# A change to a kernel

A Trainium2 kernel in raw Bass for eight cores. Each change is traced through the code before it is run; then its result is given, and at the end why.

## The inputs

From the reference program:

~~~python
D_MODEL = 1024
BATCH = 16
SEQ = 256
DEPTH = 2
DEC_BATCH = 8
DEC_SEQ = 1024
PAST_LEN = 256
GRID_W = 64
POOL_WINDOWS = (2, 4, 8, 16)
N_POOL_GROUPS = len(POOL_WINDOWS)
POOL_WIDTH = D_MODEL // 4
POOL_GROUP = POOL_WIDTH // N_POOL_GROUPS
ATTN_WIDTH = D_MODEL // 2
N_HEADS = 4
V_DIM = ATTN_WIDTH // N_HEADS
QK_DIM = V_DIM // 2
Q_BLOCK = 128
ROPE_BASE = 10000.0
ROPE_AXIS_DIM = QK_DIM // 2
CHUNK = 128
SGU_WIDTH = D_MODEL // 4
SGU_GROUPS = 4
SGU_GROUP_DIM = SGU_WIDTH // SGU_GROUPS
QK_WIDTH = N_HEADS * 2 * QK_DIM
IN_WIDTH = POOL_WIDTH + 2 * QK_WIDTH + ATTN_WIDTH + 2 * SGU_WIDTH
MIX_WIDTH = POOL_WIDTH + ATTN_WIDTH + SGU_WIDTH
SPLITS = (POOL_WIDTH, POOL_WIDTH + QK_WIDTH, POOL_WIDTH + 2 * QK_WIDTH,
          POOL_WIDTH + 2 * QK_WIDTH + ATTN_WIDTH)
D_FF = -(-8 * D_MODEL // (3 * 256)) * 256
N_MOD = 6
EPS = 1e-6
def setup_inputs(seed: int = 0) -> dict:
    key = jax.random.key(seed)
    ks = jax.random.split(key, 32)
    f32 = jnp.float32
    nrm = lambda k, shape, s: (jax.random.normal(k, shape, f32) * s)
    gain = lambda k, shape: 1.0 + 0.02 * jax.random.normal(k, shape, f32)
    return {
        "x_prompt": nrm(ks[0], (BATCH, SEQ, D_MODEL), 1.0),
        "x_sample": nrm(ks[1], (DEC_BATCH, DEC_SEQ, D_MODEL), 1.0),
        "cache_k": nrm(ks[2], (DEC_BATCH, DEPTH, PAST_LEN, N_HEADS, 2 * QK_DIM), 1.0),
        "cache_v": nrm(ks[3], (DEC_BATCH, DEPTH, PAST_LEN, N_HEADS, V_DIM), 1.0),
        "c": nrm(ks[4], (DEC_BATCH, D_MODEL), 1.0),
        "c_ctx": nrm(ks[5], (D_MODEL,), 1.0),
        "norm1_g": gain(ks[6], (DEPTH, D_MODEL)),
        "w_ada": nrm(ks[7], (DEPTH, D_MODEL, N_MOD * D_MODEL), 0.5 * D_MODEL ** -0.5),
        "b_ada": nrm(ks[8], (DEPTH, N_MOD * D_MODEL), 0.02),
        "w_in": nrm(ks[9], (DEPTH, D_MODEL, IN_WIDTH), D_MODEL ** -0.5),
        "w_pool": nrm(ks[10], (DEPTH, N_POOL_GROUPS, POOL_GROUP, POOL_GROUP), POOL_GROUP ** -0.5),
        "pool_scale": gain(ks[11], (DEPTH, POOL_WIDTH)),
        "lam_q1": nrm(ks[12], (DEPTH, QK_DIM), 0.1),
        "lam_k1": nrm(ks[13], (DEPTH, QK_DIM), 0.1),
        "lam_q2": nrm(ks[14], (DEPTH, QK_DIM), 0.1),
        "lam_k2": nrm(ks[15], (DEPTH, QK_DIM), 0.1),
        "subln_g": gain(ks[16], (DEPTH, V_DIM)),
        "sgu_norm_g": gain(ks[17], (DEPTH, SGU_WIDTH)),
        "w_sgu": nrm(ks[18], (DEPTH, SGU_GROUPS, CHUNK, CHUNK), CHUNK ** -0.5),
        "b_sgu": nrm(ks[19], (DEPTH, SGU_GROUPS, CHUNK), 0.02),
        "w_out": nrm(ks[20], (DEPTH, MIX_WIDTH, D_MODEL), MIX_WIDTH ** -0.5),
        "norm2_g": gain(ks[21], (DEPTH, D_MODEL)),
        "w_ffn_in": nrm(ks[22], (DEPTH, D_MODEL, 2 * D_FF), D_MODEL ** -0.5),
        "w_ffn_out": nrm(ks[23], (DEPTH, D_FF, D_MODEL), D_FF ** -0.5),
        "final_g": gain(ks[24], (D_MODEL,)),
    }
~~~

## The kernel

This version passes the check below. Parts that the changes do not touch are left out, as marked.

~~~python
import math
import numpy as np
import concourse.bass as bass
import concourse.mybir as mybir
from concourse.bass_utils import run_bass_kernel_spmd
F32 = mybir.dt.float32
BF16 = mybir.dt.bfloat16
AF = mybir.ActivationFunctionType
ALU = mybir.AluOpType
AX = mybir.AxisListType
D = 1024
NTOK = 1536
# ... lines 13 to 25 left out
class Count:
# ... lines 27 to 32 left out
    def up(self, key):
        self.n += self.step
        self.seen[key] = self.n
        return self.sem, self.step
    def at(self, key):
        return self.sem, (1 if self.plan is None else self.plan[key])
    def now(self):
        return self.sem, self.n
class Psum:
# ... lines 42 to 51 left out
    def take(self, key, *banks):
        assert key not in self.bank_of, key
        before = []
        for b in banks:
            o = self.owner[b]
            if o is not None and o not in before:
# ... lines 58 to 61 left out
        return [self.emptied(o) for o in before]
    def bank(self, key):
        return self.bank_of[key]
# ... lines 65 to 74 left out
    def emptied(self, key):
        return self.emptysem[self.bank_of[key]], (1 if self.plan is None else self.plan[key])
# ... lines 77 to 84 left out
def build(plan):
# ... lines 86 to 141 left out
    RSTD = sb("RSTD", [128, 512], F32)
    STG = sb("STG", [128, 2, 1024], F32)
    POOLED = sb("POOLED", [128, 2, NTOK], BF16)
    TMPF = sb("TMPF", [128, 4, 512], F32)
# ... lines 146 to 153 left out
    A_QT, A_KT, A_VT, A_UT = 0, 12288, 26624, 41184
# ... lines 155 to 157 left out
    def aview(off, nbytes, dt):
        v = ARENA[:, off // 2:(off + nbytes) // 2]
        if dt is F32:
            v = v.bitcast(F32)
        return v
    QT = aview(A_QT, 12288, BF16).rearrange("p (h n) -> p h n", h=4)
    KT = aview(A_KT, 14336, BF16).rearrange("p (h n) -> p h n", h=4)
    VT = aview(A_VT, 14560, BF16).rearrange("p (c h n) -> p c h n", c=14, h=4)
    UT = aview(A_UT, 6144, BF16).rearrange("p (j n) -> p j n", j=2)
    PP = aview(A_SH, 2 * PADW * 4, F32).rearrange("p (j n) -> p j n", j=2)
# ... lines 168 to 171 left out
    SQB = (SQ0[:, 0:512], SQ0[:, 512:1024], SQ1[:, 0:512], SQ1[:, 512:1024])
# ... lines 173 to 177 left out
    psum = Psum(nc, plan)
    counts = {}
    def count(name, step=1):
        counts[name] = Count(nc, name, plan, step)
        return counts[name]
# ... lines 183 to 187 left out
    const_pool = count("const_pool", 16)
    memset_done = count("memset_done")
    dve_hy = count("dve_hy")
    dve_y = count("dve_y")
    dve_v = count("dve_v")
    ring_in = [count(f"ring_in{i}", 16) for i in range(RING_SLOTS)]
    y_out = count("y_out", 16)
    stg_out = [count(f"stg_out{i}", 16) for i in range(2)]
    cv_in = [count(f"cv_in{i}", 16) for i in range(2)]
    pad_zero = count("pad_zero")
    ada_first = [count(f"ada_first{j}", 16) for j in range(4, 8)]
    ada_in = [count(f"ada_in{i}", 16) for i in range(4)]
    v_ones = count("v_ones")
    act_sct = count("act_sct")
    act_lam = count("act_lam")
    act_sq = count("act_sq")
    act_rstd = count("act_rstd")
    act_hy = count("act_hy")
    act_ln = count("act_ln")
    act_sgu = count("act_sgu")
    act_nb = count("act_nb")
    act_rz = count("act_rz")
    pe_sq = count("pe_sq")
    pe_pv = count("pe_pv")
    pe_nb = count("pe_nb")
    pe_piece = count("pe_piece")
    dve_lam = count("dve_lam")
# ... lines 215 to 221 stand in the diff
    dve_vn = count("dve_vn")
    dve_sgu = count("dve_sgu")
    dve_o = count("dve_o")
    dve_acc = count("dve_acc")
    tile = lambda t: slice(t * 512, (t + 1) * 512)
    cond_of = (0, 1, 1)
    kcol_of_tile = (1280, 256, 768)
    def modap(l, i, k, c):
        return MOD[:, l, i * 8 + k, c:c + 1]
    FO_PARTS = ((0, 8), (8, 8), (16, 6))
    pieces = []
    def piece(key, src, nk=8):
        pieces.append((key, src, nk))
    W_IN_ORDER = (8, 0, 5, 6, 7, 3, 1, 4, 2)
    for j in range(4):
        piece(("ada", 0, j), w_ada[0, j])
    for l in range(2):
        for i in W_IN_ORDER:
            piece(("in", l, i), w_in[l, i])
        if l == 0:
            for j in range(8, 24):
                piece(("ada", 0, j), w_ada[0, j])
        for pc in range(4):
            piece(("out", l, pc), w_out[l, pc])
        for jp in range(11):
            piece(("gate", l, jp), w_fi[l, jp])
            piece(("up", l, jp), w_fi[l, 11 + jp])
# ... lines 249 to 269 left out
    def ada1_home(j):
        i = j % 4
        if i < 2:
            return STG[:, i, :].bitcast(BF16)
        return POOLED[:].rearrange("p j n -> p (j n)")[:, 0:2048] if i == 2 else aview(NFF * NTOK * 2, 4096, BF16)
    def normed(l, w, t, k):
        if (l, w, t) == (0, 1, 0) and k >= 4:
            return aview(A_VT, 8192, F32).rearrange("p (i n) -> p i n", i=4)[:, k - 4, :]
        return TMPF[:, normed_slot(l, w, t, k), :]
# ... lines 279 to 287 left out
    def rstd(tag, t):
        if tag == NF and t >= 2:
            return STG[:, 1, 256 * t:256 * t + 256]
        return (RSTD[:], STG[:, 0, 512:1024], STG[:, 1, 512:1024])[t]
    SQ_BEFORE = (24 + 26 + 24, 24 + 26 + 24 + 21 + 26 + 24)
    QK_ORDER = (3, 1, 4, 2)
    ROTATED = [(l, i, half, t) for l in range(2) for i in QK_ORDER for half in range(2) for t in (1, 2)]
    rope_no = {key: n for n, key in enumerate(ROTATED)}
    BOUND_PARTS = [("k", None, None)] + [(kind, hh, t) for kind in "kq" for hh in range(2) for t in range(NT)]
    def bound_columns(kind, hh, t):
        if hh is None:
# ... lines 299 to 310 left out
    STEPS = [(U, kc) for U in UNITS for kc in range(U["nkc"])]
    UNIT_END = {g: U for g, (U, kc) in enumerate(STEPS) if kc == U["nkc"] - 1}
# ... lines 313 to 315 left out
    for g, (U, kc) in enumerate(STEPS):
        if kc == 0 and g > 0:
# ... lines 318 to 320 left out
    for g, (U, kc) in enumerate(STEPS):
# ... lines 322 to 338 left out
    T = lambda i: TMPF[:, i, :]
    OS = TMPF[:].rearrange("p b n -> p (b n)").rearrange("p (i c n) -> p i c n", i=2, c=8)
    def pe_program(e):
        state = {"fb": 0, "set": 0, "sq": 0}
        def ada(l, j, bank):
# ... lines 344 to 356 left out
            for w in psum.take(key, bank):
                e.wait_ge(*w)
            for k in range(8):
                for a in range(2):
                    r0 = 64 * a + 32 * (k % 2)
                    ins = e.matmul(PS[r0:r0 + 32, bank, 0:PIECE], SCT[:, k, :], slots[a][:, k, :], start=(k < 2), stop=(k >= 6),
                                   tile_position=(0, r0))
            ins.then_inc(*psum.fill(key))
        def ada_turn(l, j, bank):
            key = ("adaT", l, j)
            for w in psum.take(key, bank):
                e.wait_ge(*w)
            e.wait_ge(*psum.emptied(("ada", l, j)))
            for i in range(2):
                ins = e.matmul(PS[:, bank, 4 * i:4 * i + 4], MROW[:, i * 128:(i + 1) * 128], SEL[:], start=True, stop=True)
# ... lines 372 to 407 left out
        def rope(key):
            n = rope_no[key]
            bank = 6 + n % 2
            for w in psum.take(("rope",) + key, bank):
                e.wait_ge(*w)
            e.wait_ge(*act_ln.at(("xb",) + key))
            e.matmul(PS[:, bank, :], PM[:], XB[:, n % 3, :], start=True, stop=True).then_inc(*psum.fill(("rope",) + key))
        def group(key, pk, col0, t):
            e.wait_ge(*ring_in[slot_of[pk]].at(pk))
            bk = next_bank()
            for w in psum.take(key, bk):
                e.wait_ge(*w)
            for k in range(8):
                e.wait_ge(*hy(key[1], 1, k, t))
                ins = e.matmul(PS[:, bk, :], ring(pk)[:, k, col0:col0 + 128], HY[:, k, tile(t)], start=(k == 0), stop=(k == 7))
            ins.then_inc(*psum.fill(key))
            piece_end[pk] = key
        def v_mm(l, c):
# ... lines 426 to 430 left out
            bk = next_bank()
            key = ("v", l, c)
            for w in psum.take(key, bk):
                e.wait_ge(*w)
            for k in range(8):
                ins = e.matmul(PS[:, bk, :].rearrange("p (s n) -> p s n", s=2), HY[:, k, c * 128:(c + 1) * 128],
# ... lines 437 to 454 left out
        def sgv_gate(l, t):
            e.wait_ge(*dve_vn.at((l, t)))
            for j in range(2):
                bk = next_bank()
                key = ("gate", l, t, j)
                for w in psum.take(key, bk):
                    e.wait_ge(*w)
                for cc in range(4):
                    for gg in range(2):
                        g = 2 * j + gg
                        ins = e.matmul(PS[64 * gg:64 * gg + 64, bk, cc * 128:(cc + 1) * 128],
# ... lines 466 to 470 left out
            if p == 0:
                for w in psum.take(key, 5):
                    e.wait_ge(*w)
            e.wait_ge(*act_sq.at(("bn", l, batch, p)))
            for b, col in enumerate(bound_columns(*BOUND_PARTS[p])):
                ins = e.matmul(PS[:, 5, col:col + 2], SQB[state["sq"] % 4][:, b * 128:(b + 1) * 128], HALF2[:], start=True, stop=True)
            state["sq"] += 1
            if p == 12:
                ins.then_inc(*psum.fill(key))
            else:
                ins.then_inc(*pe_nb.up((l, batch, p)))
        def bound_turn(l, batch, bank):
            key = ("bt", l, batch)
            for w in psum.take(key, bank):
                e.wait_ge(*w)
            e.wait_ge(*dve_nb.at((l, batch, "max")))
            for a in range(2):
                ins = e.transpose(PS[0:8, bank, a * 128:(a + 1) * 128], NB[:, batch, a * 8:a * 8 + 8], IDF[:])
            ins.then_inc(*psum.fill(key))
        def bound_spread(l, batch, bank):
            key = ("bb", l, batch)
            for w in psum.take(key, bank):
                e.wait_ge(*w)
            e.wait_ge(*dve_nb.at((l, batch, "neg")))
            e.transpose(PS[:, bank, 0:8], MB, IDF[0:8, 0:8]).then_inc(*psum.fill(key))
        def scores(l, g):
            U, kc = STEPS[g]
            h = U["h"]
            sbk = (g % 2) * 2
            key = ("s", l, g)
            for w in psum.take(key, sbk, sbk + 1):
                e.wait_ge(*w)
            for (o0, w, qcol, kcol, _) in U["halves"]:
                kcs = slice(kcol + kc * 128, kcol + (kc + 1) * 128)
                qcs = slice(qcol, qcol + w)
                e.matmul(PS[:, sbk, o0:o0 + w], KT[0:64, h, kcs], QT[0:64, h, qcs], start=True, stop=True)
                ins = e.matmul(PS[:, sbk + 1, o0:o0 + w], KT[64:128, h, kcs], QT[64:128, h, qcs], start=True, stop=True)
            ins.then_inc(*psum.fill(key))
        def pv(l, g):
            U, kc = STEPS[g]
            h, last = U["h"], U["nkc"] - 1
            e.wait_ge(*psum.emptied(("s", l, g)))
            for c in range(8):
                b = c // 3
                if kc == 0 and c % 3 == 0:
                    for w in psum.take(("o", l, U["i"], b), O_BANK + b):
                        e.wait_ge(*w)
                br, blk = divmod(c, 4)
                ch = U["halves"][blk * len(U["halves"]) // 4][4][kc]
                ins = e.matmul(PS[:, O_BANK + b, (c % 3) * 129:(c % 3) * 129 + 129],
                               EB[:, (g % 6) * 2 + br, blk * 128:(blk + 1) * 128], VT[:, ch, h, 0:129],
                               start=(kc == 0 and c % 3 == 0), stop=(kc == last and (c % 3 == 2 or c == 7)))
                if kc == last and (c % 3 == 2 or c == 7):
                    ins.then_inc(*psum.fill(("o", l, U["i"], b)))
            if kc < last:
                ins.then_inc(*pe_pv.up((l, g)))
        def turn(l, U):
            i = U["i"]
            key = ("yb", l, i)
            for w in psum.take(key, 7):
# ... lines 531 to 546 left out
        for l in range(2):
            for t in range(NT):
# ... lines 549 to 552 left out
                for half in range(2):
                    group(("p1", l, 0, half, t), ("in", l, 0), half * 128, t)
# ... lines 555 to 566 left out
            for i in QK_ORDER:
# ... lines 568 to 571 left out
                for half in range(2):
                    for t in range(NT):
                        key = ("p1", l, i, half, t)
                        group(key, ("in", l, i), half * 128, t)
                        while waiting:
                            rope(waiting.pop())
                        if t > 0:
                            waiting.append((l, i, half, t))
                        sums.append((l, batch, (1 if i in (3, 4) else 7) + 3 * half + t))
# ... lines 581 to 592 left out
            while waiting:
                rope(waiting.pop())
            for j in range(2):
                for t in range(NT):
                    e.wait_ge(*dve_pool.at((l, j)))
                    bk = next_bank()
                    key = ("pm", l, j, t)
                    for w in psum.take(key, bk):
                        e.wait_ge(*w)
                    e.matmul(PS[:, bk, :], WPBD[:, l * 2 + j, :], POOLED[:, j, tile(t)], start=True, stop=True
# ... lines 603 to 626 left out
            mixed = lambda k, t: POOLED[:, k, tile(t)] if k < 2 else HY[:, k, tile(t)] if k < 6 else UT[:, k - 6, tile(t)]
            for g, (m, t) in enumerate(WO):
# ... lines 629 to 631 left out
                bk = next_bank()
                for w in psum.take(key, bk):
                    e.wait_ge(*w)
                for k in range(8):
                    if k == 4 and g >= 2:
                        stat(("n2", l), *WO[g - 2])
                    if m == 0 and k == 5:
                        e.wait_ge(*psum.emptied(("yb", l, LAST_UNIT[t])))
                    ins = e.matmul(PS[:, bk, :], ring(pk)[:, k, m % 2 * 128:m % 2 * 128 + 128], mixed(k, t),
# ... lines 641 to 646 left out
            for t in range(NT):
                for j in range(4):
                    for name in ("gate", "up"):
# ... lines 650 to 652 left out
                        bk = next_bank()
                        key = (name + "f", l, j, t)
                        for w in psum.take(key, bk):
                            e.wait_ge(*w)
                        for k in range(8):
# ... lines 658 to 661 left out
                            ins = e.matmul(PS[:, bk, :], ring(pk)[:, k, j % 2 * 128:j % 2 * 128 + 128], HY[:, k, tile(t)],
# ... lines 663 to 691 left out
            e.wait_ge(*psum.emptied(("upf", l, NFF - 2, NT - 1)))
            for m in range(6):
# ... lines 694 to 710 left out
                if m == 0:
                    e.wait_ge(*psum.emptied(("upf", l, NFF - 1, NT - 1)))
# ... lines 713 to 718 left out
            if l == 0:
                for (m, t) in FO_LAST:
                    bk = next_bank()
                    for w in psum.take(("fo", l, m, t), bk):
                        e.wait_ge(*w)
                    for part, (kb, nk) in enumerate(FO_PARTS):
                        pk = ("fo", l, 3, part)
                        e.wait_ge(*ring_in[slot_of[pk]].at(pk))
                        for k in range(nk):
                            ins = e.matmul(PS[:, bk, :], ring(pk)[:, k, m % 2 * 128:m % 2 * 128 + 128],
# ... lines 729 to 735 left out
        for s, (lo, hi) in enumerate(STRETCH):
            for m in (6, 7):
                bk = next_bank(4)
                for w in psum.take(("fo", 1, m, s), bk):
                    e.wait_ge(*w)
                for part, (kb, nk) in enumerate(FO_PARTS):
                    pk = ("fo", 1, 3, part)
                    e.wait_ge(*ring_in[slot_of[pk]].at(pk))
                    for k in range(nk):
                        ins = e.matmul(PS[:, bk, 0:hi - lo], ring(pk)[:, k, m % 2 * 128:m % 2 * 128 + 128],
# ... lines 746 to 750 left out
    def act_program(e):
        def wait_x(tag, t, k):
            if tag == ("n1", 0):
                e.wait_ge(*x_in[4 * t + k // 2].at((t, k // 2)))
            elif tag[0] == "n2":
                e.wait_ge(*psum.emptied(("wo", tag[1], k, t)))
            else:
                e.wait_ge(*psum.emptied(("fo", 0 if tag == ("n1", 1) else 1, k, t)))
# ... lines 759 to 776 left out
        def root(tag, t):
# ... lines 778 to 780 left out
            e.wait_ge(*psum.emptied(("stat", tag, t)))
# ... lines 782 to 788 left out
        def ev_pool(l, j, t):
            key = ("p1", l, 0, j, t)
            bk = psum.bank(key)
            if t == 0:
                dst = PP[:, j, 8:552].rearrange("p (s w) -> p s w", w=272)[:, :, 0:256]
                src = PS[:, bk, :].rearrange("p (s w) -> p s w", w=256)
            else:
                dst = PP[:, j, 552 + (t - 1) * 512:552 + t * 512]
                src = PS[:, bk, :]
            e.wait_ge(*psum.full(key))
            e.activation(out=dst, in_=src, func=AF.Copy).then_inc(*psum.empty(key))
        def ev_qk(l, i, half, t):
            key = ("p1", l, i, half, t)
            bk = psum.bank(key)
            e.wait_ge(*psum.full(key))
            if t == 0:
                dst = QT[:, 2 * (i - 1) + half, 0:512] if i < 3 else KT[:, 2 * (i - 3) + half, 1280:1792]
                if i < 3:
                    e.activation(out=dst, in_=PS[:, bk, :], func=AF.Copy).then_inc(*psum.empty(key))
                else:
                    e.activation(out=dst, in_=PS[:, bk, :], func=AF.Copy)
                    stage_out(half, key)
                e.wait_ge(*psum.emptied(key))
                src = dst
            else:
                n = rope_no[(l, i, half, t)]
                if n >= 3:
                    e.wait_ge(*psum.full(("rope",) + ROTATED[n - 3]))
                e.activation(out=XB[:, n % 3, :], in_=PS[:, bk, :], func=AF.Copy).then_inc(*act_ln.up(("xb", l, i, half, t)))
                e.wait_ge(*act_ln.at(("xb", l, i, half, t)))
                src = XB[:, n % 3, :]
            bound_square(l, (i - 1) % 2, (1 if i in (3, 4) else 7) + 3 * half + t, src)
        def stage_out(b, key):
            e.wait_ge(*psum.full(key))
            if stg_user[b] is not None:
# ... lines 824 to 826 left out
            e.activation(out=STG[:, b, 0:512], in_=PS[:, psum.bank(key), :], func=AF.Copy).then_inc(*psum.empty(key))
            stg_user[b] = key
        def bound_square(l, batch, p, src):
# ... lines 830 to 832 left out
            dst = SQB[n % 4] if p > 0 else SQB[n % 4].rearrange("p (h n) -> p h n", h=2)
            e.activation(out=dst, in_=src, func=AF.Square).then_inc(*act_sq.up(("bn", l, batch, p)))
# ... lines 835 to 839 left out
        def sgv_gelu(l, t):
# ... lines 841 to 846 left out
            e.activation(out=TMPF[:, 2:4, :].rearrange("p b n -> p (b n)"), in_=PS[:, 6:8, :].rearrange("p b n -> p (b n)"),
# ... lines 848 to 867 left out
        def exp(l, g):
            U, kc = STEPS[g]
            key = ("s", l, g)
            if kc == 0:
                e.wait_ge(*psum.emptied(("bb", l, U["h"] // 2)))
# ... lines 873 to 880 left out
        def silu(l, j, t):
# ... lines 882 to 884 left out
            if len(xb_ffn) >= 3:
                e.wait_ge(*psum.emptied(xb_ffn[-3]))
            xb_ffn.append(("upf", l, j, t))
            e.activation(out=XB[:, b, :], in_=PS[:, psum.bank(key), :], func=AF.Silu).then_inc(*psum.empty(key))
        def root_last(s):
# ... lines 890 to 893 left out
            e.wait_ge(*psum.emptied(("stat", NF, s)))
# ... lines 895 to 914 left out
        for l in range(2):
            for t in range(NT):
# ... lines 917 to 919 left out
                for half in range(2):
                    ev_pool(l, half, t)
                    if l == 1 and t == 0:
                        affine(1, 1, A1, 0, 2, (2 * half, 2 * half + 1))
# ... lines 924 to 940 left out
            for j in range(2):
                for t in range(NT):
                    key = ("u", l, j, t)
                    e.wait_ge(*psum.full(key))
                    e.activation(out=UT[:, j, tile(t)], in_=PS[:, psum.bank(key), :], func=AF.Gelu_apprx_tanh).then_inc(*psum.empty(key))
            for i in QK_ORDER:
                if i in (3, 4):
                    e.wait_ge(*const_ck.at(l))
                    bound_square(l, i - 3, 0, KT[:, 2 * (i - 3):2 * (i - 3) + 2, 0:256])
                for half in range(2):
                    for t in range(NT):
                        ev_qk(l, i, half, t)
                if i == 4:
                    bound_root(l, 0)
            for j in range(2):
                for t in range(NT):
                    key = ("pm", l, j, t)
                    e.wait_ge(*psum.full(key))
                    e.activation(out=POOLED[:, j, tile(t)], in_=PS[:, psum.bank(key), :], func=AF.Copy,
# ... lines 960 to 1011 left out
    def dve_program(e):
        def ada_rows(l, j):
# ... lines 1014 to 1018 left out
            e.tensor_copy(out=MROW[:], in_=PS[:, psum.bank(key), 0:PIECE]).then_inc(*psum.empty(key))
        def ada(l, j):
# ... lines 1021 to 1023 left out
            e.tensor_tensor(out=MOD[:, l, a0:a0 + 4, :].rearrange("p (a i) c -> p a i c", a=2),
                            in0=PS[:, psum.bank(key), 0:8].rearrange("p (i a c) -> p a i c", i=2, a=2),
                            in1=SVT[:, 128 + 48 * l + a0:132 + 48 * l + a0].rearrange("p (a i) -> p a i", a=2).unsqueeze(3).to_broadcast([128, 2, 2, 2]),
                            op=ALU.add).then_inc(*psum.empty(key))
            for (name, AA, goff, moff, first) in (("A1", A1, 16, 8, 4), ("A2", A2, 32, 32, 16)):
                if j in (first, first + 2):
                    n = (j - first) // 2
                    ks = slice(4 * n, 4 * n + 4)
                    e.wait_ge(*psum.emptied(key))
                    e.scalar_tensor_tensor(out=AA[:, l, ks, :], in0=MOD[:, l, moff + 4 * n:moff + 4 * n + 4, :], scalar=1.0,
                                           in1=SVT[:, goff + 8 * l + 4 * n:goff + 8 * l + 4 * n + 4].unsqueeze(2).to_broadcast([128, 4, 2]),
                                           op0=ALU.add, op1=ALU.mult).then_inc(*dve_mod.up((l, name, n)))
        def norm(l, w, t, ks):
            tag = (f"n{w}", l)
            e.wait_ge(*act_rstd.at((tag, t)))
            for k in ks:
                b = normed_slot(l, w, t, k)
                if b < 4:
                    if xr_user[b] is not None:
                        e.wait_ge(*act_hy.at(xr_user[b]))
                    xr_user[b] = (l, w, k, t)
                e.tensor_tensor(out=normed(l, w, t, k), in0=X[:, k, tile(t)], in1=rstd(tag, t),
                                op=ALU.mult).then_inc(*dve_xr.up((tag, t, k)))
        def affine(l, w, AA, shi, t, ks):
            c = cond_of[t]
            e.wait_ge(*dve_xr.at(((f"n{w}", l), t, ks[-1])))
            e.wait_ge(*dve_mod.at((l, f"A{w}", 1)))
            for k in ks:
                e.tensor_scalar(out=HY[:, k, tile(t)], in0=normed(l, w, t, k), scalar1=AA[:, l, k, c:c + 1],
                                scalar2=modap(l, shi, k, c), op0=ALU.mult, op1=ALU.add).then_inc(*dve_hy.up((l, w, k, t)))
        def gained(m, t):
            lo, hi = STRETCH[t] if m >= 6 else (t * 512, t * 512 + 512)
            e.wait_ge(*act_sq.at((NF, t, m)))
            e.tensor_scalar(out=X[:, m, lo:hi], in0=X[:, m, lo:hi], scalar1=SVT[:, 48 + m:49 + m], scalar2=None,
                            op0=ALU.mult).then_inc(*dve_acc.up(("gained", m, t)))
        def scaled(s):
            lo, hi = STRETCH[s]
            e.wait_ge(*act_rstd.at((NF, s)))
            e.wait_ge(*dve_acc.at(("gained", 7, s)))
            for half in range(2):
                ks = slice(4 * half, 4 * half + 4)
                e.tensor_tensor(out=X[:, ks, lo:hi], in0=X[:, ks, lo:hi], in1=rstd(NF, s).unsqueeze(1).to_broadcast([128, 4, hi - lo]),
# ... lines 1066 to 1086 stand in the diff
            e.wait_ge(*dve_rope.now())
        def pool_finish(l, j, half, src):
            p0, p1 = 64 * half, 64 * half + 64
            PJ = PP[p0:p1, j, :]
            seqs = lambda a, o, n: a[:, 8:552].rearrange("p (s w) -> p s w", w=272)[:, :, o:o + n]
            src = src[p0:p1]
            ends = ((src[:, 8:8 + 3 * 272].rearrange("p (s w) -> p s w", w=272)[:, :, 0:8], 0, 3),
                    (seqs(src, 248, 8), 8, 2), (src[:, 1568:1576].unsqueeze(1), 8, 1))
            for (a, ea, n) in ends:
                e.tensor_tensor(out=a, in0=a, in1=EDGE[p0:p1, j, ea:ea + 8].unsqueeze(1).to_broadcast([64, n, 8]),
                                op=ALU.mult).then_inc(*dve_rope.up("edge"))
            e.wait_ge(*dve_rope.now())
            e.scalar_tensor_tensor(out=POOLED[p0:p1, j, 0:512].rearrange("p (s w) -> p s w", w=256), in0=seqs(src, 0, 256),
                                   scalar=INVW[p0:p1, j:j + 1], in1=seqs(PJ, 0, 256), op0=ALU.mult, op1=ALU.subtract)
            e.scalar_tensor_tensor(out=POOLED[p0:p1, j, 512:1536], in0=src[:, 552:1576], scalar=INVW[p0:p1, j:j + 1],
                                   in1=PJ[:, 552:1576], op0=ALU.mult, op1=ALU.subtract).then_inc(*dve_pool.up((l, j)))
        def pool(l, j, step):
            if j == 0 and step == 0:
                shift_add(PA, PP[:, 0, :], 1, PADW, -1, 0)
                shift_add(PB, PA, 2, PADW - 1, -1, 1, 64, 128)
            if j == 0 and step == 1:
                pool_finish(l, 0, 0, PA)
                pool_finish(l, 0, 1, PB)
            if j == 1 and step == 0:
                shift_add(PA, PP[:, 1, :], 1, PADW, -1, 0)
            if j == 1 and step == 1:
                shift_add(PB, PA, 2, PADW - 1, -1, 1)
# ... lines 1114 to 1121 left out
        def bound_max(l, batch):
            key = ("bn", l, batch)
            e.wait_ge(*psum.full(key))
            for (col, nblk, dst) in ((0, 10, 12), (40, 4, 8), (56, 4, 0), (72, 8, 4)):
                ins = e.tensor_reduce(out=NB[:, batch, dst:dst + 4].rearrange("p (h r) -> p h r", h=2),
# ... lines 1127 to 1129 left out
            e.wait_ge(*psum.emptied(key))
        def bound_prod(l, batch):
            key = ("bt", l, batch)
            e.wait_ge(*psum.full(key))
            e.tensor_reduce(out=NR[:, batch, 0:2], in_=PS[0:8, psum.bank(key), 0:256].rearrange("p (a n) -> p a n", a=2), axis=AX.X,
                            op=ALU.max).then_inc(*psum.empty(key))
            e.wait_ge(*psum.emptied(key))
            e.tensor_tensor(out=NR[:, batch, 2:3], in0=NR[:, batch, 0:1], in1=NR[:, batch, 1:2],
                            op=ALU.mult).then_inc(*dve_nb.up((l, batch, "prod")))
        def bound_neg(l, batch):
            e.wait_ge(*act_nb.at((l, batch, "root")))
            e.tensor_scalar(out=MB, in0=NR[:, batch, 4:5].to_broadcast([8, 128]), scalar1=-1.0, scalar2=None,
                            op0=ALU.mult).then_inc(*dve_nb.up((l, batch, "neg")))
        def bound_bias(l, batch):
            key = ("bb", l, batch)
            e.wait_ge(*psum.full(key))
            e.tensor_reduce(out=NBA[:, batch * 4:batch * 4 + 4], in_=PS[:, psum.bank(key), 0:8].rearrange("p (u r) -> p u r", r=2),
                            axis=AX.X, op=ALU.min).then_inc(*psum.empty(key))
            e.wait_ge(*psum.emptied(key))
        def sgv_stats(l, t):
            gv = TMPF[:, 2:4, :].rearrange("p b n -> p (b n)")
            e.wait_ge(*psum.emptied(("sgv", l, t)))
            for cc in range(4):
                e.bn_stats(out=ST6[:, cc * 6:(cc + 1) * 6], in_=gv[:, cc * 256:(cc + 1) * 256]).then_inc(*dve_bn.up((l, t, "stats")))
            e.wait_ge(*dve_bn.at((l, t, "stats")))
            for cc in range(4):
                e.bn_aggr(out=ST6[:, 24 + cc * 2:26 + cc * 2], in_=ST6[:, cc * 6:(cc + 1) * 6]).then_inc(*dve_bn.up((l, t, "aggr")))
        def sgv_normed(l, t):
            gv = TMPF[:, 2:4, :].rearrange("p b n -> p (b n)")
            mv = ST6[:, 24:32].rearrange("p (c two) -> p c two", two=2)
            e.wait_ge(*act_sgu.at((l, t)))
            for cc in range(4):
                c = slice(cc * 256, (cc + 1) * 256)
                e.tensor_scalar(out=gv[:, c], in0=gv[:, c], scalar1=mv[:, cc, 0:1], scalar2=ST6[:, 36 + cc:37 + cc],
                                op0=ALU.subtract, op1=ALU.mult).then_inc(*dve_bn.up((l, t, "mul")))
            e.wait_ge(*dve_bn.at((l, t, "mul")))
            e.tensor_tensor(out=VN[:, t * 4:t * 4 + 4, :], in0=gv.rearrange("p (c n) -> p c n", c=4),
                            in1=GN[:, l, :].unsqueeze(1).to_broadcast([128, 4, 256]), op=ALU.mult).then_inc(*dve_vn.up((l, t)))
        def sgv_gate(l, t):
            for j in range(2):
                key = ("gate", l, t, j)
# ... lines 1171 to 1182 stand in the diff
                e.wait_ge(*psum.emptied(key))
                e.tensor_copy(out=VT[:, 10 + c, :, 0:128], in_=STG[:, c % 2, 0:512].rearrange("p (h n) -> p h n", h=4)
                              ).then_inc(*dve_v.up(key))
                return
            e.wait_ge(*psum.full(key))
            e.tensor_copy(out=VT[:, c - 2, :, 0:128], in_=PS[:, psum.bank(key), :].rearrange("p (h n) -> p h n", h=4)
                          ).then_inc(*psum.empty(key))
        def unit_out(l, U):
            i = U["i"]
            b = i % 2
            if i >= 2:
                e.wait_ge(*psum.full(("yb", l, i - 2)))
                e.wait_ge(*act_rz.at((l, ROOT_OF(i - 2))))
            wide = PS[:, O_BANK:O_BANK + 2, 0:387].rearrange("p b (c n) -> p b c n", n=129)
            last = PS[:, O_BANK + 2, 0:258].rearrange("p (c n) -> p c n", n=129)
            e.wait_ge(*psum.full(("o", l, i, 0)))
            e.wait_ge(*psum.full(("o", l, i, 1)))
            e.reciprocal(out=RZ[:, b, 0:6].rearrange("p (b c) -> p b c", b=2), in_=wide[:, :, :, 128]).then_inc(*dve_o.up((l, i, "r")))
            e.wait_ge(*psum.full(("o", l, i, 2)))
            e.reciprocal(out=RZ[:, b, 6:8], in_=last[:, :, 128]).then_inc(*dve_o.up((l, i, "r2")))
            e.wait_ge(*dve_o.at((l, i, "r")))
            for n in range(2):
                ins = e.tensor_tensor(out=OS[:, b, 3 * n:3 * n + 3, :], in0=wide[:, n, :, 0:128],
                                      in1=RZ[:, b, 3 * n:3 * n + 3].unsqueeze(2).to_broadcast([128, 3, 128]),
                                      op=ALU.mult)
                ins.then_inc(*psum.empty(("o", l, i, n)))
            e.wait_ge(*dve_o.at((l, i, "r2")))
            e.tensor_tensor(out=OS[:, b, 6:8, :], in0=last[:, :, 0:128],
                            in1=RZ[:, b, 6:8].unsqueeze(2).to_broadcast([128, 2, 128]),
                            op=ALU.mult).then_inc(*psum.empty(("o", l, i, 2)))
            for n in range(3):
                e.wait_ge(*psum.emptied(("o", l, i, n)))
            e.scalar_tensor_tensor(out=OS[:, b, 0:4, :], in0=OS[:, b, 4:8, :], scalar=LAM[:, 8 + l:9 + l], in1=OS[:, b, 0:4, :],
                                   op0=ALU.mult, op1=ALU.add).then_inc(*dve_o.up((l, i, "y")))
        def unit_square(l, U):
            i = U["i"]
            b = i % 2
            e.wait_ge(*dve_o.at((l, i, "y")))
            e.tensor_tensor(out=OS[:, b, 4:8, :], in0=OS[:, b, 0:4, :], in1=OS[:, b, 0:4, :], op=ALU.mult).then_inc(*dve_o.up((l, i, "sq")))
            e.wait_ge(*dve_o.at((l, i, "sq")))
            e.tensor_reduce(out=RZ[:, b, 12:16], in_=OS[:, b, 4:8, :], axis=AX.X, op=ALU.add).then_inc(*dve_o.up((l, i, "ss")))
        def unit_scale(l, U):
# ... lines 1225 to 1227 left out
            e.tensor_tensor(out=OS[:, b, 0:4, :], in0=OS[:, b, 0:4, :],
                            in1=RZ[:, b, 16:20].unsqueeze(2).to_broadcast([128, 4, 128]), op=ALU.mult).then_inc(*dve_o.up((l, i, "scaled")))
        def unit_y(l, U):
            i = U["i"]
            e.wait_ge(*psum.full(("yb", l, i)))
            e.tensor_scalar(out=HY[:, 2 + U["h"], U["y0"]:U["y0"] + 512], in0=PS[:, 7, :], scalar1=GSUB[:, l:l + 1],
                            scalar2=None, op0=ALU.mult).then_inc(*psum.empty(("yb", l, i)))
        def add_squares(tag, m, t, i):
# ... lines 1236 to 1242 left out
            e.tensor_tensor(out=XB[:, min(t, 2), cs] if m == 6 else acc, in0=acc, in1=SQB[(sums_done[0] + i) % 4][:, 0:hi - lo],
                            op=ALU.add).then_inc(*dve_acc.up((tag, m, t)))
        def resid_last(m, s):
# ... lines 1246 to 1248 left out
            e.scalar_tensor_tensor(out=X[:, m, lo:hi], in0=PS[:, psum.bank(key), 0:hi - lo], scalar=modap(1, 5, m, min(s, 1)),
                                   in1=X[:, m, lo:hi], op0=ALU.mult, op1=ALU.add).then_inc(*psum.empty(key))
        def resid(key, l, gi, m, t):
            e.wait_ge(*psum.full(key))
            e.scalar_tensor_tensor(out=X[:, m, tile(t)], in0=PS[:, psum.bank(key), :], scalar=modap(l, gi, m, cond_of[t]),
                                   in1=X[:, m, tile(t)], op0=ALU.mult, op1=ALU.add).then_inc(*psum.empty(key))
        def ffn(l, j, t):
            key = ("upf", l, j, t)
            e.wait_ge(*psum.full(key))
            e.wait_ge(*psum.emptied(("gatef", l, j, t)))
            e.tensor_tensor(out=ACTB[:, j, tile(t)], in0=PS[:, psum.bank(key), :], in1=XB[:, len(ffn_done) % 3, :], op=ALU.mult).then_inc(*psum.empty(key))
            ffn_done.append(key)
        def lam_sums():
            e.wait_ge(*const_lam.at("lamv"))
            lv = LV[:, 0:512].rearrange("p (l b two n) -> p l b two n", l=2, b=2, two=2)
            e.tensor_tensor(out=LV[:, 512:768].rearrange("p (l b n) -> p l b n", l=2, b=2), in0=lv[:, :, :, 0, :],
                            in1=lv[:, :, :, 1, :], op=ALU.mult).then_inc(*dve_lam.up("prod"))
            e.wait_ge(*dve_lam.at("prod"))
            e.tensor_reduce(out=LAM[:, 0:4], in_=LV[:, 512:768].rearrange("p (a n) -> p a n", a=4), axis=AX.X,
                            op=ALU.add).then_inc(*dve_lam.up("sum"))
        def lam_values():
            e.wait_ge(*act_lam.at("exp"))
            for l in range(2):
                e.scalar_tensor_tensor(out=LAM[:, 8 + l:9 + l], in0=LAM[:, 5 + 2 * l:6 + 2 * l], scalar=-lam_init(l),
                                       in1=LAM[:, 4 + 2 * l:5 + 2 * l], op0=ALU.add, op1=ALU.subtract)
                e.tensor_scalar(out=GSUB[:, l:l + 1], in0=SVT[:, 60 + l:61 + l], scalar1=1.0 - lam_init(l), scalar2=None, op0=ALU.mult)
# ... lines 1275 to 1287 left out
        e.tensor_reduce(out=SEL[:].rearrange("p (a c) -> p a c", a=2), in_=IDF[:].rearrange("p (a h c) -> p a c h", a=2, h=2)[:, :, 0:2, :],
                        axis=AX.X, op=ALU.add)
# ... lines 1290 to 1299 left out
        for l in range(2):
# ... lines 1301 to 1321 left out
            for i in QK_ORDER:
                n = 0
                for half in range(2):
                    for t in range(1, NT):
                        ev_qk(l, i, half, t)
# ... lines 1327 to 1399 left out
                    if n in (2, 4):
                        norm(1, 1, n // 2 - 1, range(8))
        resid_last(6, 0)
        for t in range(NT):
            add_squares(NF, 5, t, 12 + t)
            gained(5, t)
        for s in range(4):
            if s > 0:
                resid_last(6, s)
            resid_last(7, s)
            add_squares(NF, 6, s, 15 + 2 * s)
            gained(6, s)
            gained(7, s)
            if s > 0:
                scaled(s - 1)
        scaled(3)
    def pool_program(e):
        def ada_pair(p):
            if p == 0:
                for j in range(2):
                    e.wait_ge(*dve_xr.at((("n2", 0), 1 + j, 7)))
                    e.wait_ge(*stg_out[j].at(("p1", 0, 4, j, 0)))
            elif p == 1:
                e.wait_ge(*psum.full(("wo", 0, 7, NT - 1)))
            else:
                e.wait_ge(*psum.full(("ada", 1, 2 * p - 4)))
            for j in (2 * p, 2 * p + 1):
# ... lines 1427 to 1432 stand in the diff
            if key[0] == "in" and key[2] == 7:
                l = key[1]
                if l == 0:
                    e.dma_start(out=ROPEC[:], in_=c_ropec).then_inc(*const_pool.up("ropec"))
                    e.dma_start(out=ROPES[:], in_=c_ropes).then_inc(*const_pool.up("ropes"))
                    e.dma_start(out=WPBD[:].rearrange("p j n -> p (j n)"), in_=w_pool).then_inc(*const_pool.up("wpool"))
                    e.dma_start(out=WST[:].rearrange("p j n -> p (j n)"), in_=w_sT).then_inc(*const_pool.up("wst"))
                    e.dma_start(out=PM[:], in_=c_pm).then_inc(*const_pool.up("all"))
                    e.wait_ge(*hy(0, 1, 6, 0))
                    e.wait_ge(*hy(0, 1, 7, 0))
                    e.wait_ge(*psum.full(("ada", 0, 6)))
                else:
                    e.wait_ge(*psum.full(("fo", 0, 7, NT - 1)))
                for (a, n) in ((0, 8), (264, 16), (536, 16), (1576, 8)):
                    ins = e.memset(PP[:, :, a:a + n], 0.0)
                ins.then_inc(*pad_zero.up(l))
                for cc in range(2):
                    e.dma_start(out=VT[:, cc, :, 0:128], in_=cv[l, cc * 128:(cc + 1) * 128, :].rearrange("p (h n) -> p h n", h=4)
                                ).then_inc(*cv_in[cc].up(l))
                e.dma_start(out=KT[:, :, 0:256], in_=ck[l].rearrange("p (h n) -> p h n", h=4)).then_inc(*const_ck.up(l))
                e.memset(VT[:, :, :, 128:130], 1.0).then_inc(*v_ones.up(l))
            if key == ("up", 0, 1):
                ada_pair(1)
            if key == ("gate", 0, 2):
                ada_pair(0)
            if key[0] in ("gate", "up") and key[1] == 0 and key[2] >= 4:
                while pairs_in[0] < ADA_PAIRS and ada_slot(pairs_in[0] - 2) <= 4 * key[2] - (15 if key[0] == "gate" else 14):
                    ada_pair(pairs_in[0])
                    pairs_in[0] += 1
            if key == ("in", 0, W_IN_ORDER[0]):
# ... lines 1463 to 1468 stand in the diff
                e.wait_ge(*psum.full(piece_end[in_slot[i]]))
            e.dma_start(out=RING[:, i, 0:nk * PIECE], in_=src).then_inc(*ring_in[i].up(key))
            in_slot[i] = key
            if key == ("up", 0, 10):
                while pairs_in[0] < ADA_PAIRS:
                    ada_pair(pairs_in[0])
                    pairs_in[0] += 1
    def sp_program(e):
        def load_x(t):
            for kp in range(4):
                e.dma_start(out=X[:, 2 * kp:2 * kp + 2, tile(t)], in_=xin[t, kp].rearrange("p (i n) -> p i n", i=2)
                            ).then_inc(*x_in[4 * t + kp].up((t, kp)))
        e.dma_start(out=SVT[:], in_=svt_d).then_inc(*const_first.up("sv"))
        e.dma_start(out=IDF[:], in_=c_ident).then_inc(*const_first.up("ident"))
        load_x(0)
        load_x(1)
        e.wait_ge(*ring_in[slot_of[("in", 0, 8)]].at(("in", 0, 8)))
        load_x(2)
        e.dma_start(out=GN[:].rearrange("p l n -> p (l n)"), in_=sgn).then_inc(*const_sp.up("gn"))
        e.dma_start(out=BSG[:].rearrange("p j n -> p (j n)"), in_=b_sgu).then_inc(*const_sp.up("bsg"))
        e.dma_start(out=INVW[:], in_=c_invw).then_inc(*const_sp.up("invw"))
        e.dma_start(out=EDGE[:], in_=c_edge).then_inc(*const_sp.up("all"))
        e.dma_start(out=LV[:, 0:512], in_=lamv).then_inc(*const_lam.up("lamv"))
        for l in range(2):
            for c in range(4):
                key = ("v", l, c)
                e.wait_ge(*psum.emptied(key))
                e.dma_start(out=nv_o[c // 2, l, (c % 2) * 128:(c % 2) * 128 + 128, :], in_=STG[:, c % 2, 0:512]
                            ).then_inc(*stg_out[c % 2].up(key))
            for h in range(4):
                key = ("p1", l, 3 + h // 2, h % 2, 0)
                e.wait_ge(*psum.emptied(key))
                e.dma_start(out=nk_o[l, h], in_=STG[:, h % 2, 0:512]).then_inc(*stg_out[h % 2].up(key))
        for s, (lo, hi) in enumerate(STRETCH):
            for half in range(2):
                ks = slice(4 * half, 4 * half + 4)
                e.wait_ge(*dve_y.at((s, half)))
                e.dma_start(out=yout[:, ks, lo:hi], in_=X[:, ks, lo:hi]).then_inc(*y_out.up((s, half)))
        e.wait_ge(*y_out.at((3, 1)))
        for b in range(2):
            e.wait_ge(*stg_out[b].at(("p1", 1, 4, b, 0)))
# ... lines 1510 to 1533 left out
def _consts():
# ... lines 1535 to 1555 left out
    for j in range(2):
        for half in range(2):
            w = POOL_WINDOWS[2 * j + half]
            ps = slice(half * 64, half * 64 + 64)
# ... lines 1560 to 1632 left out
~~~

## The check

Each version is built for the chip and then run in the instruction-level simulator with its race detector on. The run must end, and the outputs must be finite and agree with the reference within bounds. A version can fail by a data race, a semaphore race, a deadlock, NaN or inf, wrong values, a read of memory that it has not written, or a refusal by the build. The simulator fills memory that was never written with NaN and refuses most reads of bytes that still belong to an earlier tile. The race detector takes semaphore waits and drains, with what follows from them, as order. Queue order serves between TensorE's matmuls and transposes, except in the row-tile case below; on another engine it does not order a compute instruction's write after an earlier compute instruction's read, whatever the distance. It also counts as data races, when nothing orders them, two engines on one PSUM bank and 32-partition quadrant, reads included; two matmuls from different row tiles of one tiling mode into one bank and quadrant; and two Pool instructions in which different Q7 cores both read or both write the same 16 partitions, the cores being counted from each operand's start partition. A wait on an engine's compute instruction covers its earlier compute instructions. Most reads of SBUF or PSUM bytes last written under another tensor's name are refused, padding included.

## Change 1, to the kernel above

~~~diff
--- before.py
+++ after.py
@@ -215,7 +215,7 @@
     dve_mod = count("dve_mod")
     dve_xr = count("dve_xr")
     dve_rope = count("dve_rope")
-    dve_qk = count("dve_qk")
+    pool_qk = count("pool_qk")
     dve_pool = count("dve_pool")
     dve_nb = count("dve_nb")
     dve_bn = count("dve_bn")
@@ -1066,21 +1066,17 @@
                                 op=ALU.mult).then_inc(*dve_y.up((s, half)))
         def ev_qk(l, i, half, t):
             key = ("p1", l, i, half, t)
-            h = 2 * (i - 1) + half if i < 3 else 2 * (i - 3) + half
             rk = (l, i, half, t)
-            b, bk = rope_no[rk] % 2, psum.bank(key)
+            n = rope_no[rk]
+            b, bk = n % 2, psum.bank(key)
             cs = slice((t - 1) * 512, t * 512)
-            if dve_qk.n:
-                e.wait_ge(*dve_qk.now())
+            if n >= 2:
+                e.wait_ge(*pool_qk.at(ROTATED[n - 2]))
             e.wait_ge(*dve_sgu.now())
             e.wait_ge(*act_ln.at(("xb",) + rk))
             e.tensor_tensor(out=TMPF[:, 2 * b, :], in0=PS[:, bk, :], in1=ROPEC[:, cs], op=ALU.mult).then_inc(*psum.empty(key))
             e.wait_ge(*psum.full(("rope",) + rk))
             e.tensor_tensor(out=TMPF[:, 2 * b + 1, :], in0=PS[:, 6 + b, :], in1=ROPES[:, cs], op=ALU.mult).then_inc(*psum.empty(("rope",) + rk))
-            dst = QT[:, h, t * 512:t * 512 + 512] if i < 3 else KT[:, h, kcol_of_tile[t]:kcol_of_tile[t] + 512]
-            e.wait_ge(*psum.emptied(key))
-            e.wait_ge(*psum.emptied(("rope",) + rk))
-            e.tensor_tensor(out=dst, in0=TMPF[:, 2 * b, :], in1=TMPF[:, 2 * b + 1, :], op=ALU.add).then_inc(*dve_qk.up(rk))
         def shift_add(dst, src, lo, hi, sh_a, sh_b, p0=0, p1=128):
             e.tensor_tensor(out=dst[p0:p1, lo:hi], in0=src[p0:p1, lo + sh_a:hi + sh_a],
                             in1=src[p0:p1, lo + sh_b:hi + sh_b], op=ALU.add).then_inc(*dve_rope.up("shift"))
@@ -1171,12 +1167,13 @@
                 e.wait_ge(*psum.full(key))
                 if dve_sgu.n:
                     e.wait_ge(*dve_sgu.now())
-                e.tensor_tensor(out=TMPF[:, j, :].rearrange("p (c n) -> p c n", c=4),
+                biased = (RSTD[:], STG[:, 0, 512:1024])[j]
+                e.tensor_tensor(out=biased.rearrange("p (c n) -> p c n", c=4),
                                 in0=PS[:, psum.bank(key), :].rearrange("p (c n) -> p c n", c=4),
                                 in1=BSG[:, l * 2 + j, :].unsqueeze(1).to_broadcast([128, 4, 128]), op=ALU.add).then_inc(*psum.empty(key))
                 e.wait_ge(*psum.emptied(key))
                 e.wait_ge(*psum.emptied(("u", l, j, t)))
-                e.tensor_tensor(out=UT[:, j, tile(t)], in0=TMPF[:, j, :], in1=UT[:, j, tile(t)], op=ALU.mult).then_inc(*dve_sgu.up((l, j, t)))
+                e.tensor_tensor(out=UT[:, j, tile(t)], in0=biased, in1=UT[:, j, tile(t)], op=ALU.mult).then_inc(*dve_sgu.up((l, j, t)))
         def ev_v(l, c):
             key = ("v", l, c)
             if c < 4:
@@ -1427,6 +1424,16 @@
                 e.dma_start(out=ada1_home(j), in_=w_ada[1, j]).then_inc(*ada_in[j % 4].up(j))
         def first_ada_piece(j):
             e.dma_start(out=ada_home(j), in_=w_ada[0, j]).then_inc(*ada_first[j - 4].up(j))
+        def rotated(l, i):
+            for half in range(2):
+                for t in (1, 2):
+                    rk = (l, i, half, t)
+                    b = rope_no[rk] % 2
+                    h = 2 * (i - 1) + half if i < 3 else 2 * (i - 3) + half
+                    dst = QT[:, h, t * 512:t * 512 + 512] if i < 3 else KT[:, h, kcol_of_tile[t]:kcol_of_tile[t] + 512]
+                    e.wait_ge(*psum.emptied(("p1",) + rk))
+                    e.wait_ge(*psum.emptied(("rope",) + rk))
+                    e.tensor_tensor(out=dst, in0=TMPF[:, 2 * b, :], in1=TMPF[:, 2 * b + 1, :], op=ALU.add).then_inc(*pool_qk.up(rk))
         in_slot = [None] * RING_SLOTS
         pairs_in = [2]
         for key, src, nk in pieces:
@@ -1463,6 +1470,8 @@
                 for j in range(4, 8):
                     first_ada_piece(j)
             i = slot_of[key]
+            if in_slot[i] is not None and in_slot[i][0] == "in" and in_slot[i][2] in QK_ORDER:
+                rotated(*in_slot[i][1:])
             if in_slot[i] is not None and (in_slot[i][0] == "fo" and in_slot[i][3] < 2):
                 e.wait_ge(*pe_piece.at(in_slot[i]))
             elif in_slot[i] is not None:
~~~

### Trace

1. Hunks in order.
- Count `dve_qk` becomes `pool_qk`, step 1.
- DVE `ev_qk`: the wait on `dve_qk.now()` becomes `pool_qk.at(ROTATED[n - 2])`. The two waits on `emptied` and the final add into `QT`/`KT` go. The products stay in `TMPF` blocks 2b and 2b+1.
- DVE `sgv_gate`: scratch `TMPF[:, j, :]` becomes `RSTD` or `STG[:, 0, 512:1024]`.
- Pool: new `rotated(l, i)`, four adds from `TMPF` to `QT`/`KT`, counting `pool_qk`.
- Pool: `rotated` is called when a ring slot that held a QK piece is reused.

2. Rename. `pool_qk` is a new name, so its only uses are those in the diff: the `up` in `rotated` and the `at` in `ev_qk`. Had an unshown line used `dve_qk`, it would have had to appear in the diff. So no reader of `QT` or `KT` ever waited on that counter directly, and none waits on `pool_qk` now. The ordering from add to `scores` must therefore come through something else.

3. Rotation numbers. `QK_ORDER = (3, 1, 4, 2)`, two halves, t in (1, 2), gives 16 keys per layer. Layer 0: n = 0 is (0,3,0,1), n = 1 is (0,3,0,2), n = 2 is (0,3,1,1), n = 14 is (0,2,1,1), n = 15 is (0,2,1,2). Layer 1 ends with n = 30 and 31, (1,2,1,1) and (1,2,1,2). The add of n is awaited by DVE at n+2. So n = 30 and 31 have no waiter at all, and n = 14 and 15 are awaited only in layer 1.

4. Does the pairing deadlock? For piece 3, DVE writes n = 0 into blocks 0, 1 and n = 1 into blocks 2, 3, with no Pool wait. Pool adds n = 0 after both `emptied` waits and increments; DVE then does n = 2. The last rope of the piece runs on PE only after the first group of piece 1, whose weights are in another slot, loaded before that slot of piece 3 is reused if slots go round. `slot_of` and `RING_SLOTS` are among the left-out lines. The rows printed show no cycle: each Pool wait concerns a piece already loaded, and each DVE wait an add Pool reaches without a later piece.

5. Operands of the add. `TMPF` is F32 in SBUF, `QT`/`KT` BF16 in SBUF, and no PSUM operand appears, so GpSimd may run it. All operands start at partition 0 and span 128, so each Q7 core stays on its own partitions. Product writes come first: `emptied(("p1",)+rk)` and `emptied(("rope",)+rk)` are incremented by the two DVE multiplies themselves. The read after write on `TMPF` closes there. For n >= 2 inside a layer, `pool_qk` at n-2 closes the overwrite of `TMPF` blocks.

6. Gate scratch. Is `RSTD` or `STG[:, 0, 512:1024]` still being read? Those hold rstd for t = 0 and 1, read by DVE `norm` into `normed`. PE's gate matmuls follow `dve_vn.at((l, t))`, a later DVE instruction, whose completion covers the earlier norms; DVE waits on `psum.full(key)` of the gate. The output DMAs touch only `STG[:, i, 0:512]`, and `stage_out` writes only 0:512. Between two trips `dve_sgu.now()` orders reuse. The multiply into `UT` waits on `emptied(key)`, set by the bias add. This hunk closes.

7. How were `scores` reads of `QT`/`KT` ordered before? PE `scores` waits only on `psum.take`. `bound_turn` waits on `dve_nb.at((l, batch, "max"))`, a DVE instruction, and a wait on an engine's compute instruction covers its earlier compute instructions. The old add was a DVE instruction, so a DVE wait on PE could carry it. After the change the add is on Pool, and a DVE wait carries only what DVE has itself awaited: Pool adds up to n-2.

8. Test on layer 1. After `ev_qk` for n = 31, DVE has awaited `pool_qk` at n = 29. n = 30 and 31 write `QT[:, 3, 512:1024]` and `QT[:, 3, 1024:1536]`, since h = 2*(2-1)+1 = 3. `scores` for h = 3 reads `QT[0:64, 3, qcs]` and the upper half. Candidate links: `emptied(("s", ...))` comes from ACT's `exp`; `bb` waits on `dve_nb` "neg"; `psum.emptied` of o comes from DVE. ACT's `bound_square` reads `XB`, not `QT`, so it does not pull Pool in. None passes through Pool after n = 29.

9. Could a ring load carry it? Pool issues the reuse of the slot of ("in", 1, 2) after the adds. The pieces following it in order are ("out", 1, ...) and gate and up pieces, which PE awaits in the output projection and FFN, after the scores. In layer 0, ada pieces j = 8..23 are consumed near attention, and a wait on one might help there; the printed rows do not show it. Layer 1 has no such pieces. A DMA issue on Pool also does not by itself show that the preceding add has completed: the Trainium skill's GPSIMD page says completion gates what waits on the instruction's semaphore, not the next Pool instruction.

10. Second exposure. `OS` is `TMPF` seen as two 1024-column halves: `OS[:, 0]` is blocks 0, 1 and `OS[:, 1]` blocks 2, 3. `unit_out` for i = 0 writes `OS[:, 0, 0:6, :]`, and the waits for units below 2 are only on `psum.full(("o", l, i, n))`. Pool's add of n = 30 reads blocks 0, 1; n = 31 reads blocks 2, 3, which unit 1 writes. Previously the reader was DVE's own add, covered through `dve_nb` and PE. Now DVE overwrites bytes that Pool may still read, with no wait in between.

11. Weighing. The build and the Q7 partition rule give no fault, and no wait cycle is shown. On time alone the adds probably finish well before head 3 is scored, so values would tend to be right, but the detector takes only waits and drains as order. Unordered pairs in layer 1 are Pool's write of `QT` head 3 against PE's read, and Pool's read of `TMPF` against DVE's write of `OS`; layer 0's n = 14, 15 may show them sooner. The forecast is a data race.

Verdict before the run: it fails with a data race (chance of passing: 8 in 100).

### Result

The version failed with a data race.

~~~text
RaceCondition: Single-core race (core 0)
WRITE(TMPF) without proper synchronization with prior op READ(TMPF) which is Pool instruction #52, but this WRITE is only synchronized with Pool instructions through #51.
Prior Instruction I-14344 :  PL TensorTensor out=[dt.bfloat16@ARENA_set+5120:[[36336, 128], [1, 512]]] in=[dt.float32@TMPF_set:[[2048, 128], [1, 512]], dt.float32@TMPF_set+512:[[2048, 128], [1, 512]]] op=AluOpType.add  update:S[pool_qk]++1
Current Instruction I-12329 : DVE TensorTensor out=[dt.float32@TMPF_set:[[2048, 128], [1, 384]]] in=[dt.float32@PS_set+2048:[[4096, 128], [129, 3], [1, 128]], dt.float32@RZ_set:[[40, 128], [1, 3], [0, 128]]] op=AluOpType.mult  update:S[bank_empty4]++1
~~~

## Trying a fix

Step 10 found this. The write is `unit_out`'s first product into `OS[:, 0]`; 5120 = 3*1536 + 512 makes #52 the add of n = 14 or 30. #51 is likely n - 1. DVE needs the final count before unit 0; step 8's `scores` needs its head's count.

~~~diff
--- before.py
+++ after.py
@@ -499,4 +499,6 @@
             sbk = (g % 2) * 2
             key = ("s", l, g)
+            if kc == 0:
+                e.wait_ge(*pool_qk.at((l, 1 + h // 2, h % 2, 2)))
             for w in psum.take(key, sbk, sbk + 1):
                 e.wait_ge(*w)
@@ -1188,4 +1190,6 @@
             i = U["i"]
             b = i % 2
+            if i == 0:
+                e.wait_ge(*pool_qk.at((l, 2, 1, 2)))
             if i >= 2:
                 e.wait_ge(*psum.full(("yb", l, i - 2)))
~~~

The DVE wait covers the last reads of all four `TMPF` blocks, and later norms and FFN writes follow it. Each unit's PE wait covers its head's query adds and, by `QK_ORDER`, the earlier key adds. The risk is a deadlock if Pool reaches the last `rotated` only after a piece that needs attention finished; the slot map is left out, but reuse in ring order makes that unlikely. Another hidden reader is possible. Chance of passing: 80 in 100.

The patched version passed the check.

The pass bears out that the two waits close the reported race and that no deadlock arises in this build; the patched version was not run on a chip. The patch cures the fault and keeps the adds on Pool. One wait is wider than the overwrite needs: `unit_out` first writes blocks 2 and 3 in unit 1, yet unit 0 also awaits their last add. The wait in `scores` was not tested alone. Ring order rested on left-out lines. "#51 is likely n - 1" fits the printed ones: `rotated` issues the adds of n - 1 and n with only waits between them, and DVE awaits n - 1 before its products of n + 1.

## Why change 1 failed

The check's rule decides: between engines only waits and drains give order, and a lagged wait on `ROTATED[n - 2]` leaves the last two adds of a layer unawaited before attention. Before the change the add was DVE's own, so a later DVE count that PE awaits, such as `dve_nb`, could cover it; the calls that fix this order are left out. The Trainium skill's overview page calls the engines independent and unsynchronised access to the same memory a real hazard, so a chip is exposed; whether the bytes would be overtaken in time was not run.

The trace in hindsight. The cause was reached; step 10 decided it, after step 3's count of unawaited adds.

Step 10 has one false clause: "the waits for units below 2 are only on `psum.full(("o", l, i, n))`". `unit_out` also waits on `dve_o.at((l, i, "r"))` before its first `OS` write; that is DVE's own count, so the conclusion stands.

Step 8 has one too: "ACT's `bound_square` reads `XB`, not `QT`" holds only for t > 0. For t = 0 ACT's `ev_qk` sets `src = dst`, so it reads `QT` or `KT`; ACT wrote those columns itself. For part 0 `bound_square` also reads `KT` columns 0:256, which the cache DMA filled; ACT awaits `const_ck`, and Pool issues that DMA before the layer's adds. So neither read pulls in the layer's last adds, and the conclusion stands.

The result settles the doubt over TMPF. The message did not name step 8's read of `QT` head 3, but by the printed lines the failing version leaves it unordered, and the patched version awaits each head's adds in `scores`. Unit 1's overwrite of blocks 2 and 3 is covered by the wait in `unit_out` at i = 0.

Step 4 rested on the left-out `slot_of` and `RING_SLOTS`. Step 9's layer 0 remark and step 11's finishing times were guesses. Step 6 omitted the Pool loads into `STG[:, i, :]`.

To carry over. When work moves from one engine to another, list every later reader or writer of its output and every later writer of its inputs that relied on the old engine's completion. Check that waits, direct or through other engines, cover the last instances of the new count, not only those a lagged n − 2 wait covers.
